# A change to a kernel

A Trainium2 kernel in raw Bass. Each change is traced through the code before it is run; then its result is given, and at the end why.

## The inputs

From the reference program:

~~~python
D_MODEL = 1024
BATCH = 1
SEQ = 256
DEPTH = 2
N_MIXERS = 2
N_A = (DEPTH + 1) // 2
N_B = DEPTH // 2
EPS = 1e-6
A_HEADS = 4
A_DQK = D_MODEL // 8
A_DV = D_MODEL // 4
A_CHUNK = 64
A_TOK = 2 * A_HEADS * A_DQK + 2 * A_HEADS * A_DV + 2 * A_HEADS
B_HEADS = 16
B_KV_HEADS = 2
B_GROUP = B_HEADS // B_KV_HEADS
B_HD = D_MODEL // 16
B_WINDOW = 128
B_BLOCK = 128
B_TOK = (B_HEADS + 2 * B_KV_HEADS) * B_HD
ROT_DIM = B_HD // 4
ROPE_THETA = 500000.0
N_MEM = 256
M_HEADS = 4
M_HD = D_MODEL // 8
M_Q = M_HEADS * M_HD
A_IN = A_TOK + M_Q
B_IN = B_TOK + M_Q
A_OUT = A_HEADS * A_DV + M_Q
B_OUT = B_HEADS * B_HD + M_Q
D_FF = 256 * ((8 * D_MODEL // 3 + 255) // 256)
HEAD_DIM = 64
BLOCK_Q = 128
NORM_EPS = 1e-6
MLA_HEADS = 8
MLA_Q_RANK = 256
MLA_KV_RANK = 128
MLA_NOPE = 64
MLA_ROPE = 32
MLA_V = 64
ROPE_BASE = 10000.0
DIFF_HEADS = 4
DIFF_QK = 64
DIFF_V = 2 * DIFF_QK
DIL_CONFIGS = ((128, 1), (512, 4), (2048, 16))
DIL_GROUPS = len(DIL_CONFIGS)
DIL_HEADS_PER_GROUP = 4
def setup_inputs(seed=0):
    out = dict(first_inputs(seed))
    for name, value in second_inputs(seed + 1).items():
        if name != "x":
            out[name + "_2"] = value
    return out
def setup_inputs(seed=0):
    import zlib
    import numpy as np
    out = dict(_drawn_inputs(seed))
    spreads = {}
    factors = {'mem_norm_g': 7.283,
     'xa_q_norm_g': 8.0,
     'xa_k_norm_g': 8.0,
     'a_h_norm_g': 2.908,
     'b_q_norm_g': 8.0,
     'b_k_norm_g': 8.0,
     'b_sinks': 38.272,
     'ev_cq_g_2': 5.752,
     'ev_ckv_g_2': 3.177,
     'ev_lam_k2_2': 34.456,
     'ffn_conv_b_2': 5.046,
     'ev_lam_q1_2': 8.0,
     'ev_lam_k1_2': 8.0,
     'ev_subln_g_2': 8.0,
     'ev_post_g_2': 3.341,
     'od_pre_g_2': 3.13,
     'od_post_g_2': 3.967,
     'ffn_post_g_2': 2.774}
    for name, (base, spread) in spreads.items():
        noise = np.random.default_rng([zlib.crc32(name.encode()), seed]).standard_normal(out[name].shape)
        drawn = base * np.exp(spread * noise) if base else spread * noise
        out[name] = __import__('jax').numpy.asarray(drawn.astype(out[name].dtype))
    for name, factor in factors.items():
        out[name] = (out[name] * factor).astype(out[name].dtype)
    return out
~~~

## The kernel

This version passes the check below. Parts that the changes do not touch are left out, as marked.

~~~python
from contextlib import ExitStack
import numpy as np
import concourse.bass as bass
from concourse import mybir
F32 = mybir.dt.float32
F32R = mybir.dt.float32r
I32 = mybir.dt.int32
ALU = mybir.AluOpType
ACT = mybir.ActivationFunctionType
AX = mybir.AxisListType.X
P = 128
D = 1024
T = 256
KD = D // P
# ... lines 15 to 22 left out
STAGE_UNITS = [
    ("mem", [16] * 4),
    ("ffn1_0", FFN_UNITS), ("mix_a", [16] * 14 + [12] * KD), ("ffn2_0", FFN_UNITS),
# ... lines 26 to 29 left out
OUT_TILES = {12: 1, 8: 1, 4: 2}
LATE_SCALED = ("mix_a", "ffn2_0", "ffn1_1", "mix_b", "ffn2_1", "mix_e", "mix_o")
# ... lines 32 to 37 left out
NORMS = ["mem", "ffn1_0", "mix_a", "ffn2_0", "ffn1_1", "mix_b", "ffn2_1",
# ... lines 39 to 41 left out
def split_below(split, c, cnt, upto):
    while cnt.split < min(upto, c.units):
        split(c, cnt.split, None)
        cnt.split += 1
def split_hi(c, u, turn):
# ... lines 47 to 50 left out
    if u >= SPLIT:
        c.act.wait_ge(c.unit_done, u - SPLIT + 1 + step)
    for s in (slice(0, n // 2), slice(n // 2, n)):
        c.act.activation(c.whi[:, slot, s], c.wraw[:, raw, s], ACT.Copy).then_inc(c.hi_ready, 1)
def split_lo(c, u, turn):
    step = 0 if turn is None else turn[0] * turn[1]
    raw, slot, n = u % RAW, u % SPLIT, SIZES[u]
    for half, s in enumerate((slice(0, n // 2), slice(n // 2, n))):
        c.dve.wait_ge(c.hi_ready, 2 * u + half + 1 + step * 2)
        last = c.dve.tensor_tensor(c.wlo[:, slot, s], c.wraw[:, raw, s], c.whi[:, slot, s].bitcast(F32), ALU.subtract)
    last.then_inc(c.lo_ready, 1)
def load_unit(c, u, turn):
    step = 0 if turn is None else turn[0] * turn[1]
    n = SIZES[u]
    if u >= RAW:
        c.sp.wait_ge(c.lo_ready, u - RAW + 1 + step)
    off = int(OFFSETS[u]) if turn is None else turn[0] * (turn[1] * n * P) + int(OFFSETS[u])
    src = c.stream[bass.ds(off, n * P)].rearrange("(p n) -> p n", p=P)
    c.sp.dma_start(c.wraw[:, u % RAW, 0:n], src).then_inc(c.raw_in[u % RAW], 16)
def load_stage(c, name, sizes):
    u, end = FIRST_UNIT[name], FIRST_UNIT[name] + len(sizes)
    while u < end:
# ... lines 73 to 76 left out
        if laps > 1:
            with c.sp.Fori(0, laps) as lap:
# ... lines 79 to 91 left out
        last = pe.matmul(out, a, b, start=start and i == 0, stop=stop and i == 2, skip_group_check=skip)
# ... lines 93 to 96 left out
def first_products_pe(c, cnt, bank, u, ready, late):
    for k in range(KD):
        if late and k == KD - 1:
            norm_sum_pe(c, cnt)
        c.pe.wait_ge(ready[0], ready[1] + k)
        for half in range(2):
            last = mm3(c.pe, bank[:, half * T:(half + 1) * T], *block(c, u, half * KD + k),
                       c.xhi[:, k, :], c.xlo[:, k, :], k == 0 and half == 0, k == KD - 1, skip=True)
    return last
def norm_sum_pe(c, cnt):
    cnt.sq += KD
    c.pe.wait_ge(c.sq_added, cnt.sq)
# ... lines 109 to 111 left out
        c.pe.wait_ge(c.hn_inv, cnt.hn)
    c.pe.matmul(c.ps_sum[:, 0:T], c.mean_d[:, :], c.acc[:, :], start=True, stop=True).then_inc(c.sum_done, 1)
    cnt.norm += 1
def act_step(c, cnt, ins):
    cnt.step += 1
    ins.then_inc(c.act_steps, 1)
    c.act.wait_ge(c.act_steps, cnt.step)
def logs_act(c):
    c.act.preload_act_table_set("natural_log_exp_and_others")
def inverse_root_act(c, cnt, dst, src):
    act_step(c, cnt, c.act.activation(dst, src, ACT.Ln, bias=c.eps[:, 0:1]))
    return c.act.activation(dst, dst, ACT.Exp, scale=-0.5)
def inverse_act(c, cnt):
    c.act.wait_ge(c.sum_done, cnt.norm + 1)
    inverse_root_act(c, cnt, c.inv[:, :], c.ps_sum[:, 0:T]).then_inc(c.inv_ready, 1)
    cnt.norm += 1
# ... lines 128 to 136 stand in the diff
        cnt.xn += 1
def normed_dve(c, cnt, src, gain):
    inverse_dve(c, cnt)
    for k in range(KD + 1):
        if k < KD:
            c.dve.scalar_tensor_tensor(c.xn[:, k, :], src[:, k, :], c.gains[:, gain + k:gain + k + 1],
                                       c.inv[:, :], ALU.mult, ALU.mult).then_inc(c.xn_ready, 1)
        if k:
            c.dve.wait_ge(c.xhi_ready, cnt.xn + k)
            c.dve.tensor_tensor(c.xlo[:, k - 1, :], c.xn[:, k - 1, :], c.xhi[:, k - 1, :].bitcast(F32),
                                ALU.subtract).then_inc(c.xlo_ready, 1)
    cnt.xn += KD
def tile(k, turn, tiles):
    return slice(k * T, (k + 1) * T) if turn is None else bass.ds(turn * (tiles * T) + k * T, T)
def ahead_hi_act(c, cnt, n, turn, step):
    s = tile(n, turn, 2)
    c.act.wait_ge(c.xn_ready, cnt.xn + n + 1 + step)
    c.act.activation(c.xhi2[:, s], c.xn2[:, s], ACT.Copy).then_inc(c.xhi_ready, 1)
def ahead_dve(c, gain, n, turn):
    s = tile(n, turn, 2)
    g = c.gains[:, gain + n:gain + n + 1] if turn is None else c.gains[:, bass.ds(turn * 2 + gain + n, 1)]
# ... lines 158 to 162 left out
def ffn_pe(c, cnt, name):
    pe, u0, g0 = c.pe, FIRST_UNIT[name], cnt.out
    late = name in LATE_SCALED
    if name != "ffn1_0" and not late:
        norm_sum_pe(c, cnt)
    def up(j, turn):
# ... lines 169 to 174 left out
        if j == 0:
            last = first_products_pe(c, cnt, bank, u, (c.xlo_ready, cnt.xn + 1), late)
        else:
            for half in range(2):
                for k in range(KD):
                    last = mm3(pe, bank[:, half * T:(half + 1) * T], *block(c, u, half * KD + k),
                               c.xhi[:, k, :], c.xlo[:, k, :], k == 0, k == KD - 1)
        last.then_inc(c.unit_done, 1)
# ... lines 183 to 193 left out
    def down(n, turn):
# ... lines 195 to 197 left out
        for half in range(2):
            u = u0 + 2 * n + half
            pe.wait_ge(c.lo_ready, u + 1 + step * 2)
            for i in range(NF // 2):
                k = half * (NF // 2) + i
# ... lines 203 to 206 left out
            last.then_inc(c.unit_done, 1)
    down(0, None)
    down(1, None)
    with pe.Fori(0, KD // 2 - 1) as lap:
        for n in range(2, 4):
            down(n, lap)
    cnt.out = g0 + KD
    cnt.xn += KD
    cnt.ffn += 1
def hidden_slice(turn, j):
    return slice(j * T, (j + 1) * T) if turn is None else bass.ds(turn * (4 * T) + j * T, T)
def tap(c, conv, j, side, which, turn):
    col = conv + (side * NF + j) * 4 + which
    return c.taps[:, col:col + 1] if turn is None else c.taps[:, bass.ds(turn * 16 + col, 1)]
def ffn_act(c, cnt, name, conv, after, ahead):
    act, u0, g0 = c.act, FIRST_UNIT[name], cnt.out
# ... lines 223 to 230 stand in the diff
        step = 0 if turn is None else turn * 4
        n = NF * cnt.ffn + j
        split_hi(c, u0 + j + 2, None if turn is None else (turn, 4))
        act.wait_ge(c.unit_done, u0 + j + 1 + step)
        act.activation(c.gate[:, j % 2, :], c.ps_gemm[:, (g0 + j) % 4, 0:T], ACT.Silu).then_inc(c.gate_ready, 1)
        act.wait_ge(c.bank_free, g0 + j + 1 + step)
        act.activation(c.hhi[:, hidden_slice(turn, j)], c.hid[:, j % 2, :], ACT.Copy).then_inc(c.hid_hi_ready, 1)
    def silu(j, step):
        if late:
            act.wait_ge(c.bank_free, g0 + j + 1 + step)
        else:
            act.wait_ge(c.conv_ready, NF * cnt.conv + j + 1 + step)
        act.activation(c.gate[:, j % 2, :], c.cv[:, j % 2, 0, :], ACT.Silu).then_inc(c.gate_ready, 1)
    def rounded(j, turn, step):
        act.wait_ge(c.hid_ready, NF * cnt.two + j + 1 + step)
        act.activation(c.hhi[:, hidden_slice(turn, j)], c.hid[:, j % 2, :], ACT.Copy).then_inc(c.hid_hi_ready, 1)
    def convolved(j, turn):
        step = 0 if turn is None else turn * 4
        split_hi(c, u0 + j + 2, None if turn is None else (turn, 4))
        if j:
            silu(j - 1, step)
        if not late:
            act.wait_ge(c.unit_done, u0 + j + 1 + step)
            if NF * cnt.two + j >= 2:
                act.wait_ge(c.hid_ready, NF * cnt.two + j - 1 + step)
        for side in range(0 if late else 2):
            act.activation(c.cv[:, j % 2, side, :], c.ps_gemm[:, (g0 + j) % 4, side * T:(side + 1) * T], ACT.Identity,
                           bias=tap(c, conv, j, side, 3, turn),
                           scale=tap(c, conv, j, side, 2, turn)).then_inc(c.tap_ready, 1)
        if j:
            rounded(j - 1, turn, step)
    if conv is None and not late:
# ... lines 263 to 267 left out
    else:
# ... lines 269 to 278 left out
        cnt.conv += not late
    logs_act(c)
    u0, g0 = u0 + NF, g0 + NF
    def output(n, turn):
        step = 0 if turn is None else turn * 2
        for half in range(1 if n == KD - 1 else 2):
            u = u0 + 2 * n + half + 2
            if u < c.units:
                split_hi(c, u, None if turn is None else (turn, 4))
        act.wait_ge(c.bank_free, g0 + n + 1 + step)
        if cnt.sq + n >= 2:
            act.wait_ge(c.sq_added, cnt.sq + n - 1 + step)
        act.activation(c.sq[:, n % 2, :], after[:, n * T:(n + 1) * T] if turn is None else
                       after[:, bass.ds(turn * (2 * T) + n * T, T)], ACT.Square).then_inc(c.sq_ready, 1)
        if ahead:
            ahead_hi_act(c, cnt, n, turn, step)
    with act.Fori(0, KD // 2 - 1) as lap:
        for n in range(2):
            output(n, lap)
    output(KD - 2, None)
    output(KD - 1, None)
    cnt.ffn += 1
    cnt.out += NF + KD
    cnt.sq += KD
    cnt.split = min(u0 + 2 * KD + 1, c.units)
    if ahead:
        cnt.xn += KD
    if conv is None:
        split_below(split_hi, c, cnt, u0 + 2 * KD + 2)
# ... lines 308 to 314 stand in the diff
        inverse_dve(c, cnt)
    def rest(j, turn):
        step = 0 if turn is None else turn * 4
        dve.wait_ge(c.hid_hi_ready, NF * cnt.ffn + j + 1 + step)
        s = hidden_slice(turn, j)
        dve.tensor_tensor(c.hlo[:, s], c.hid[:, j % 2, :], c.hhi[:, s].bitcast(F32),
                          ALU.subtract).then_inc(c.hid_lo_ready, 1)
    def gated(j, turn):
        step = 0 if turn is None else turn * 4
        split_lo(c, u0 + j + 2, None if turn is None else (turn, 4))
        dve.wait_ge(c.gate_ready, NF * cnt.ffn + j + 1 + step)
        dve.tensor_tensor(c.hid[:, j % 2, :], c.gate[:, j % 2, :], c.ps_gemm[:, (g0 + j) % 4, T:2 * T],
                          ALU.mult).then_inc(c.bank_free, 1)
        rest(j, turn)
    def gate(j, step):
        dve.wait_ge(c.gate_ready, NF * cnt.ffn + j + 1 + step)
        dve.tensor_tensor(c.hid[:, j % 2, :], c.gate[:, j % 2, :], c.cv[:, j % 2, 1, :], ALU.mult).then_inc(c.hid_ready, 1)
    def convolved(j, turn):
        step = 0 if turn is None else turn * 4
        m = NF * cnt.conv + j
        split_lo(c, u0 + j + 2, None if turn is None else (turn, 4))
# ... lines 336 to 338 left out
        if late:
            dve.wait_ge(c.unit_done, u0 + j + 1 + step)
# ... lines 341 to 344 left out
        for back in () if late else (1, 2):
            for side in range(2):
# ... lines 347 to 349 left out
                ins = dve.scalar_tensor_tensor(v, bank[:, side * T:(side + 1) * T - back],
                                               tap(c, conv, j, side, 2 - back, turn), v, ALU.mult, ALU.add)
# ... lines 352 to 355 left out
    if conv is None and not late:
        with dve.Fori(0, NF // 4) as lap:
            for j in range(4):
                gated(j, lap)
        for j in range(NF // 4 * 4, NF):
            gated(j, None)
    else:
        for j in range(4):
            convolved(j, None)
        with dve.Fori(0, NF // 4 - 1) as lap:
            for j in range(4, 8):
                convolved(j, lap)
        for j in range(NF // 4 * 4, NF):
            convolved(j, None)
        gate(NF - 1, 0)
        rest(NF - 1, None)
        cnt.conv += not late
# ... lines 373 to 379 stand in the diff
        dve.wait_ge(c.unit_done, u0 + 2 * n + 2 + step * 2)
        bank = c.ps_gemm[:, (g0 + n % 2) % 4, 0:T]
        s = slice(n * T, (n + 1) * T) if turn is None else bass.ds(turn * (2 * T) + n * T, T)
        if conv is None:
            ins = dve.scalar_tensor_tensor(c.x2[:, s], bank, 0.5, c.x2[:, s], ALU.mult, ALU.add)
        else:
            ins = dve.tensor_copy(c.xn2[:, s], bank)
        ins.then_inc(c.bank_free, 1)
        if ahead is not None:
            dve.wait_ge(c.bank_free, g0 + n + 1 + step)
            ahead_dve(c, ahead, n, turn)
        add_squares(c, cnt, n, n == 0 and turn is None, step)
        if ahead is not None:
            ahead_lo_dve(c, cnt, n, turn, step)
    output(0, None)
    output(1, None)
    with dve.Fori(0, KD // 2 - 2) as lap:
        for n in range(2, 4):
            output(n, lap)
    output(KD - 2, None)
    output(KD - 1, None)
# ... lines 401 to 407 stand in the diff
        split_below(split_lo, c, cnt, u0 + 2 * KD + 2)
def add_squares(c, cnt, n, first, step):
    c.dve.wait_ge(c.sq_ready, cnt.sq + n + 1 + step)
    if first:
        if cnt.norm:
            c.dve.wait_ge(c.sum_done, cnt.norm)
        ins = c.dve.tensor_copy(c.acc[:, :], c.sq[:, n % 2, :])
    else:
        c.dve.wait_ge(c.sq_added, cnt.sq + n + step)
        ins = c.dve.tensor_tensor(c.acc[:, :], c.acc[:, :], c.sq[:, n % 2, :], ALU.add)
    ins.then_inc(c.sq_added, 1)
def all_squares_act(c, cnt, src, written, value, step=1, ahead=False):
    for k in range(KD):
        c.act.wait_ge(written, value + step * k)
        if cnt.sq + k >= 2:
            c.act.wait_ge(c.sq_added, cnt.sq + k - 1)
        c.act.activation(c.sq[:, k % 2, :], src[:, k, :], ACT.Square).then_inc(c.sq_ready, 1)
        if ahead:
            ahead_hi_act(c, cnt, k, None, 0)
    cnt.sq += KD
    if ahead:
        cnt.xn += KD
def all_squares_dve(c, cnt):
    for k in range(KD):
# ... lines 432 to 437 stand in the diff
        if k < KD:
            c.dve.scalar_tensor_tensor(c.xn[:, k, :], c.xn[:, k, :], c.gains[:, gain + k:gain + k + 1],
                                       c.inv[:, :], ALU.mult, ALU.mult).then_inc(c.post_scaled, 1)
        if 0 < k <= KD:
            c.dve.wait_ge(c.post_scaled, KD * cnt.post + k)
            c.dve.tensor_tensor(c.x[:, k - 1, :], c.x[:, k - 1, :], c.xn[:, k - 1, :], ALU.add).then_inc(c.post_added, 1)
            if ahead is not None:
                c.dve.wait_ge(c.post_added, KD * cnt.post + k)
                ahead_dve(c, ahead, k - 1, None)
        if ahead is not None and 1 < k <= KD + 1:
            ahead_lo_dve(c, cnt, k - 2, None, 0)
        if k >= lag and cnt.post < 3:
            add_squares(c, cnt, k - lag, k == lag, 0)
    if ahead is not None:
        cnt.xn += KD
    split_below(split_lo, c, cnt, cnt.split + 1)
    cnt.post += 1
    cnt.sq += KD
def post_norm_act(c, cnt, ahead=False):
    inverse_act(c, cnt)
    if cnt.post == 3:
        return
    all_squares_act(c, cnt, c.x, c.post_added, KD * cnt.post + 1, ahead=ahead)
    split_below(split_hi, c, cnt, cnt.split + 1)
    cnt.post += 1
# ... lines 463 to 473 left out
def feature_tiles_pe(c, cnt, u, tiles, ks, x_hi, x_lo, ready=None, done=True, late=False):
    c.pe.wait_ge(c.lo_ready, u + 1)
    for t in range(tiles):
        if t % 2 == 0:
            bank = next_bank(c, cnt)
        if ready is not None and ks == KD:
            if t == 0:
                last = first_products_pe(c, cnt, bank, u, ready, late)
# ... lines 482 to 487 left out
    if done:
        last.then_inc(c.unit_done, 1)
def token_unit_pe(c, u, banks, width, ks, per, part, x_hi, x_lo, first_block=0):
    c.pe.wait_ge(c.lo_ready, u + 1)
    for tt in range(2):
        for j in range(per):
            k = part * per + j
# ... lines 495 to 498 left out
    last.then_inc(c.unit_done, 1)
def token_tiles_pe(c, cnt, u, units, width, ks, x_hi, x_lo, first_block=0):
    banks = [next_bank(c, cnt), next_bank(c, cnt)]
    for i in range(units):
        token_unit_pe(c, u + i, banks, width, ks, ks // units, i, x_hi, x_lo, first_block)
def split_for(split, c, cnt, u):
    split_below(split, c, cnt, u + 1 + SPLIT)
def take(c, cnt, u, dst, src_cols, scale=None, tt=None):
    split_for(split_lo, c, cnt, u)
    c.dve.wait_ge(c.unit_done, u + 1)
    src = bank_of(c, cnt.out)[:, src_cols] if not isinstance(src_cols, tuple) else src_cols[0](bank_of(c, cnt.out))
    if tt is not None:
        ins = c.dve.tensor_scalar(dst, src, c.inv_col[:, tt:tt + 1], None, ALU.mult)
    else:
        both = c.inv[:, :].unsqueeze(1).to_broadcast([P, 2, T])
        dst, src = (v.rearrange("p (k t) -> p k t", t=T) for v in (dst, src))
        if scale is None:
            ins = c.dve.tensor_tensor(dst, src, both, ALU.mult)
        else:
            ins = c.dve.scalar_tensor_tensor(dst, src, scale, both, ALU.mult, ALU.mult)
    ins.then_inc(c.bank_free, 1)
    cnt.out += 1
def copy_out(c, cnt, u, dst):
    split_for(split_lo, c, cnt, u)
    c.dve.wait_ge(c.unit_done, u + 1)
    c.dve.tensor_copy(dst, bank_of(c, cnt.out)).then_inc(c.bank_free, 1)
# ... lines 525 to 528 left out
        last = c.pe.transpose(c.ps_t[:, tt:tt + 1], c.inv[0:1, tt * P:(tt + 1) * P], c.ident[0:1, 0:1])
# ... lines 530 to 536 left out
def head_squares_act(c, cnt, src, ready, value):
# ... lines 538 to 540 left out
    c.act.activation(c.hsq[:, 0:src.shape[-1]], src, ACT.Square).then_inc(c.hn_sq, 1)
# ... lines 542 to 548 left out
def head_sum_pe(c, cnt, mean, width, parts=1):
# ... lines 550 to 554 left out
        last = c.pe.matmul(c.ps_sum[:, 0:width], mean[:, :], c.hsq[:, i * width:(i + 1) * width],
                           start=i == 0, stop=i == parts - 1)
# ... lines 557 to 569 left out
def prob_block(c, job, slot, b):
    if not job.differ:
        return c.ss[:, slot, b * P:(b + 1) * P]
    per = job.width // P
    h, k = divmod(b, per)
    return c.ss[:, slot, 2 * h * job.width + k * P:2 * h * job.width + (k + 1) * P]
def scores_pe(c, job, n, bank, part=None):
    half = -(-len(job.scores) // 2)
    maps = job.scores if part is None else job.scores[:half] if part == 0 else job.scores[half:]
# ... lines 579 to 587 left out
        last = c.pe.transpose(c.ps_t[:, b % 4 * P:(b % 4 + 1) * P], prob_block(c, job, n % 3, b), c.ident[:, :])
# ... lines 589 to 603 left out
        last = c.act.activation(e, e, ACT.Exp, bias=c.small[:, s, 16 + h:17 + h], accum_out=c.small[:, s, 32 + h:33 + h])
# ... lines 605 to 657 left out
def outputs_dve(c, cnt, job, n, bank):
# ... lines 659 to 666 left out
    else:
        c.dve.wait_ge(c.values_done, n + 1)
        dst, tiles = job.raw
        c.dve.tensor_copy(dst, bank[:, 0:tiles * P].rearrange("p (n t) -> p n t", t=P)).then_inc(c.values_taken, 1)
def attention_pe(c, cnt, jobs, after=None):
# ... lines 672 to 693 left out
def attention_act(c, cnt, jobs, after=None):
# ... lines 695 to 706 left out
def attention_dve(c, cnt, jobs, after=None):
# ... lines 708 to 731 left out
def query_gain_dve(c, cnt, gain):
    dve_step(c, cnt, c.dve.tensor_tensor(c.qk_gain[:, :], c.gains[:, gain:gain + 1], c.gains[:, gain + 1:gain + 2], ALU.mult))
# ... lines 734 to 742 left out
def project_pe(c, cnt, u0, ks, y_ready):
    c.pe.wait_ge(*y_ready)
    per = OUT_TILES[ks]
    for i in range(KD // per):
        feature_tiles_pe(c, cnt, u0 + i, per, ks, c.y_hi, c.y_lo)
def project_act(c, cnt, u0, ks, src, ahead=False):
    per = OUT_TILES[ks]
    wide = min(per, 2)
    for n in range(0, KD, wide):
        u = u0 + n // per
        split_below(split_hi, c, cnt, u + 3 if u < u0 + (KD - 1) // per else u + 2)
        cnt.out += 1
        for k in range(n, n + wide):
            c.act.wait_ge(c.bank_free, cnt.out)
            if cnt.sq >= 2:
                c.act.wait_ge(c.sq_added, cnt.sq - 1)
            c.act.activation(c.sq[:, k % 2, :], src[:, k, :], ACT.Square).then_inc(c.sq_ready, 1)
            cnt.sq += 1
            if ahead:
                ahead_hi_act(c, cnt, k, None, 0)
    if ahead:
        cnt.xn += KD
    if src is c.x:
        split_below(split_hi, c, cnt, u + 3)
def project_dve(c, cnt, u0, ks, post, ahead=None):
    per = OUT_TILES[ks]
# ... lines 769 to 775 stand in the diff
        if post:
            ins = c.dve.tensor_copy(c.xn2[:, s], bank)
        else:
            ins = c.dve.tensor_tensor(c.x2[:, s], c.x2[:, s], bank, ALU.add)
        ins.then_inc(c.bank_free, 1)
        cnt.out += 1
        for k in range(n, n + wide):
            if ahead is not None:
                c.dve.wait_ge(c.bank_free, cnt.out)
                ahead_dve(c, ahead, k, None)
            add_squares(c, cnt, k, k == 0, 0)
            if ahead is not None:
                ahead_lo_dve(c, cnt, k, None, 0)
    if not post:
        split_below(split_lo, c, cnt, u + 3)
    cnt.sq += KD
    if ahead is not None:
        cnt.xn += KD
def memory_pe(c, cnt):
    norm_sum_pe(c, cnt)
    feature_tiles_pe(c, cnt, 0, 2, KD, c.xhi, c.xlo, (c.xlo_ready, 1))
    cnt.xn += KD
    feature_tiles_pe(c, cnt, 1, 2, KD, c.xhi, c.xlo)
    banks = [next_bank(c, cnt), next_bank(c, cnt)]
    token_unit_pe(c, 2, banks, 4 * P, KD, KD // 2, 0, c.xhi, c.xlo)
    norm_sum_pe(c, cnt)
# ... lines 802 to 809 stand in the diff
    c.act.wait_ge(c.x_in, 16)
# ... lines 811 to 820 stand in the diff
    split_below(split_lo, c, cnt, 3)
    c.dve.wait_ge(c.x_in, 16)
# ... lines 823 to 828 stand in the diff
def mix_a_pe(c, cnt, a):
    pe, u0 = c.pe, FIRST_UNIT["mix_a"]
    for i in range(6):
        feature_tiles_pe(c, cnt, u0 + i, 2, KD, c.xhi, c.xlo, (c.xlo_ready, cnt.xn + 1) if i == 0 else None, late=True)
        if i == 1:
            inverse_columns_pe(c, cnt)
        if 1 <= i <= 4:
            head_sum_pe(c, cnt, c.mean_128, 2 * T)
    cnt.xn += KD
    gates = next_bank(c, cnt)
    for side in range(2):
        for k in range(KD):
            last = pe.matmul(gates[0:4, side * T:(side + 1) * T], c.w_gate[:, k, 4 * side:4 * side + 4], c.xn[:, k, :],
                             start=k == 0, stop=k == KD - 1)
    last.then_inc(c.gates_done, 1)
    jobs, n, banks = memory_jobs(c), cnt.job, []
# ... lines 845 to 863 left out
    for h in range(A_HEADS):
        last = pe.matmul(c.ps_s[:, h * T:(h + 1) * T], c.one_row[0:4, h, :], a.neg_m[0:4, :], start=True, stop=True)
# ... lines 866 to 887 left out
        last = pe.matmul(bank[:, h * P:(h + 1) * P], a.k[:, h, P:T], a.q[:, h, P:T], start=True, stop=True)
# ... lines 889 to 909 left out
def mix_a_act(c, cnt, a):
    act, u0 = c.act, FIRST_UNIT["mix_a"]
    inverse_act(c, cnt)
    act.dma_start(a.norm_gain, c.dram["a_norm"].to_broadcast([P, D])).then_inc(c.a_gain_in, 16)
    g0 = cnt.out
    for i in range(6):
        split_for(split_hi, c, cnt, u0 + i)
# ... lines 917 to 920 left out
        elif i < 4:
# ... lines 922 to 928 left out
    def unit(i):
        split_for(split_hi, c, cnt, u0 + 6 + i)
    def output_gates(chunk):
        act.wait_ge(c.inv_columns, cnt.columns)
        for tt in range(2):
            act.wait_ge(c.unit_done, u0 + 12 + 2 * chunk)
# ... lines 935 to 962 left out
    for tt in range(2):
        for h in range(A_HEADS):
# ... lines 965 to 968 left out
            act.activation(c.hsq[:, i % 2 * A_V:(i % 2 + 1) * A_V], bank_of(c, cnt.out)[:, 0:A_V], ACT.Square,
# ... lines 970 to 980 left out
def mix_a_dve(c, cnt, a, gain):
    dve, u0 = c.dve, FIRST_UNIT["mix_a"]
    inverse_dve(c, cnt)
    for i in range(6):
        dst, scale = ((c.mq, None), (a.q, P ** -0.5), (a.k, None))[i // 2]
        take(c, cnt, u0 + i, pair(dst, i % 2), slice(0, 2 * T), scale)
        if i == 0:
            query_gain_dve(c, cnt, c.g_xa[0])
        elif i < 3:
# ... lines 990 to 992 left out
        elif i < 5:
# ... lines 994 to 1001 left out
    dve_step(c, cnt, dve.tensor_scalar(a.gi[0:4, :], a.gi[0:4, :], c.gate_bias[0:4, 0:1], None, ALU.add))
    dve_step(c, cnt, dve.tensor_scalar(a.z[0:4, :], a.z[0:4, :], c.gate_bias[0:4, 1:2], None, ALU.add))
# ... lines 1004 to 1024 left out
    def unit(i):
        split_for(split_lo, c, cnt, u0 + 6 + i)
# ... lines 1027 to 1043 left out
        last = dve.tensor_scalar(a.w0[:, h, :], c.ps_s[:, h * T:(h + 1) * T], a.g_col[:, h:h + 1], 0.0, ALU.add, ALU.min)
    for h in range(A_HEADS):
        last = dve.tensor_scalar(a.w1[:, h, :], c.ps_s[:, h * T + P:(h + 1) * T], a.g_col[:, 4 + h:5 + h], 0.0,
                                 ALU.add, ALU.min)
# ... lines 1048 to 1100 left out
def space_b(c):
# ... lines 1102 to 1104 left out
    b.gain = rows.take(B_GROUPS * B_HD)
    b.qk = [room.take(B_GROUPS * B_HD).rearrange("p (h d) -> p h d", d=B_HD) for _ in range(2)]
    b.sq = rows.take(B_GROUPS * B_HD)
# ... lines 1108 to 1114 left out
    b.freq, b.half = room.take(B_ROT), room.take(2 * B_ROT)
# ... lines 1116 to 1136 left out
def mix_b_pe(c, cnt, b):
    pe, u0 = c.pe, FIRST_UNIT["mix_b"]
    for i in range(2):
        feature_tiles_pe(c, cnt, u0 + i, 2, KD, c.xhi, c.xlo, (c.xlo_ready, cnt.xn + 1) if i == 0 else None, late=True)
# ... lines 1141 to 1185 left out
def mix_b_act(c, cnt, b):
    act, u0 = c.act, FIRST_UNIT["mix_b"]
    inverse_act(c, cnt)
    for dst, src in ((b.gain, c.dram["b_gain"].to_broadcast([P, B_GROUPS * B_HD])), (b.mask, c.dram["b_mask"]),
                     (b.sinks, c.dram["b_sinks"].to_broadcast([P, 16])), (b.freq, c.dram["b_freq"].to_broadcast([P, B_ROT])),
                     (b.pos_raw, c.dram["positions"])):
        act.dma_start(dst, src).then_inc(c.b_in, 16)
    g0 = cnt.out
    jobs, n = memory_jobs(c), cnt.job
    def squares(tt):
# ... lines 1196 to 1198 left out
        act.activation(b.sq, b.qk[tt].rearrange("p h d -> p (h d)"), ACT.Square).then_inc(c.b_squares_ready, 1)
# ... lines 1200 to 1202 left out
    for i in range(2):
        split_for(split_hi, c, cnt, u0 + i)
# ... lines 1205 to 1207 left out
    split_for(split_hi, c, cnt, u0 + 2)
    head_inverse_act(c, cnt, 2 * T)
    split_for(split_hi, c, cnt, u0 + 3)
    act.wait_ge(c.b_angles_ready, 1)
    act.activation(b.sin[:, :], b.angle[:, :], ACT.Sin).then_inc(c.b_sines_ready, 1)
    act.activation(b.cos[:, :], b.half[:, :], ACT.Sin).then_inc(c.b_sines_ready, 1)
    logs_act(c)
    exps_act(c, jobs[0], n)
    split_for(split_hi, c, cnt, u0 + 4)
    exps_act(c, jobs[1], n + 1)
    split_for(split_hi, c, cnt, u0 + 5)
    turned_act(c, cnt, jobs[0], n, 0)
    split_below(split_hi, c, cnt, u0 + 8)
# ... lines 1221 to 1242 left out
    attention_act(c, cnt, window_jobs(c, b), lambda i: split_for(split_hi, c, cnt, u0 + 6))
    project_act(c, cnt, u0 + 7, 12, c.x, True)
def mix_b_dve(c, cnt, b, gain):
    dve, u0 = c.dve, FIRST_UNIT["mix_b"]
# ... lines 1247 to 1257 left out
    split_for(split_lo, c, cnt, u0 + 2)
# ... lines 1259 to 1268 left out
    dve_step(c, cnt, dve.tensor_scalar(b.half, b.angle, np.pi / 2, None, ALU.add))
    dve_step(c, cnt, dve.tensor_scalar(b.turns, b.half, np.pi, -TWO_PI, ALU.is_gt, ALU.mult))
    dve_step(c, cnt, dve.tensor_tensor(b.half, b.half, b.turns, ALU.add))
    dve_step(c, cnt, dve.tensor_scalar(b.half, b.half, 3.1415925, -3.1415925, ALU.min, ALU.max))
# ... lines 1273 to 1276 left out
    split_for(split_lo, c, cnt, u0 + 4)
# ... lines 1278 to 1281 left out
    split_below(split_lo, c, cnt, u0 + 8)
    for tt in range(2):
        dve.wait_ge(c.unit_done, u0 + 7)
# ... lines 1285 to 1291 left out
    for tt in range(2):
        x = b.qk[tt]
        dve.wait_ge(c.b_squares_ready, tt + 1)
        dve_step(c, cnt, dve.tensor_reduce(b.ss, b.sq.rearrange("p (h d) -> p h d", d=B_HD), AX, ALU.add))
# ... lines 1296 to 1298 left out
        dve_step(c, cnt, dve.tensor_tensor(x, x, b.gain.rearrange("p (h d) -> p h d", d=B_HD), ALU.mult))
        x1, x2 = x[:, :, 0:B_ROT], x[:, :, B_ROT:2 * B_ROT]
        cos, sin = (t[:, tt * B_ROT:(tt + 1) * B_ROT].unsqueeze(1).to_broadcast([P, B_GROUPS, B_ROT]) for t in (b.cos, b.sin))
        for dst, v, table in ((b.r[0], x1, cos), (b.r[1], x2, sin), (b.r[2], x2, cos), (b.r[3], x1, sin)):
            last = dve.tensor_tensor(dst, v, table, ALU.mult)
# ... lines 1304 to 1308 left out
    attention_dve(c, cnt, window_jobs(c, b), lambda i: split_for(split_lo, c, cnt, u0 + 6))
# ... lines 1310 to 1380 left out
def mix_e_pe(c, cnt, e):
    pe, u0 = c.pe, FIRST_UNIT["mix_e"]
    for i in range(7):
        feature_tiles_pe(c, cnt, u0 + i, 2 if i < 6 else 1, KD, c.xhi, c.xlo, (c.xlo_ready, cnt.xn + 1) if i == 0 else None, late=True)
# ... lines 1385 to 1388 left out
        elif i == 3:
# ... lines 1390 to 1411 left out
def mix_e_act(c, cnt, e):
    act, u0 = c.act, FIRST_UNIT["mix_e"]
    inverse_act(c, cnt)
    for dst, name in ((e.cos, "e_cos"), (e.sin, "e_sin"), (e.mask, "e_mask"), (e.alibi, "e_alibi"),
                      (e.lam[0:64, :], "e_lam")):
        act.dma_start(dst, c.dram[name]).then_inc(c.e_tables_in, 16)
# ... lines 1418 to 1421 left out
    split_for(split_hi, c, cnt, u0 + 1)
    head_squares_act(c, cnt, e.latent[:, 0:2, :].rearrange("p k t -> p (k t)"), c.bank_free, g0 + 1)
    split_for(split_hi, c, cnt, u0 + 2)
    head_inverse_act(c, cnt, T)
    head_squares_act(c, cnt, e.latent[:, 2, :], c.bank_free, g0 + 2)
    split_for(split_hi, c, cnt, u0 + 3)
# ... lines 1428 to 1430 left out
    split_for(split_hi, c, cnt, u0 + 4)
    latent_hi(2)
    split_below(split_hi, c, cnt, u0 + 12)
# ... lines 1434 to 1437 left out
    def after(i):
        split_for(split_hi, c, cnt, u0 + 10)
# ... lines 1440 to 1448 left out
def mix_e_dve(c, cnt, e, gain):
    dve, u0 = c.dve, FIRST_UNIT["mix_e"]
    inverse_dve(c, cnt)
    halves = (slice(0, B_HD), 0), (slice(B_HD, P), 1)
    def copies(u, pieces, late=True):
        split_below(split_lo, c, cnt, min(u + 3, u0 + 12))
        dve.wait_ge(c.unit_done, u + 1)
        bank = bank_of(c, cnt.out)
        for dst, rows, cols in pieces:
            src = bank[rows, cols]
            if not late:
                last = dve.tensor_copy(dst, src)
            elif cols == both:
                last = dve.tensor_tensor(dst.rearrange("p (k t) -> p k t", t=T), src.rearrange("p (k t) -> p k t", t=T),
                                         c.inv[rows, :].unsqueeze(1).to_broadcast([P, 2, T]), ALU.mult)
            else:
                last = dve.tensor_tensor(dst, src, c.inv[rows, :], ALU.mult)
# ... lines 1466 to 1511 left out
    for dst, table in ((e.qr, e.cos), (e.qs, e.sin)):
        bank = bank_of(c, cnt.out).rearrange("p (k t) -> p k t", t=T)
        dve.tensor_tensor(dst, bank, table.unsqueeze(1).to_broadcast([P, 2, T]), ALU.mult).then_inc(c.bank_free, 1)
# ... lines 1515 to 1526 left out
    def after(i):
        split_for(split_lo, c, cnt, u0 + 10)
# ... lines 1529 to 1569 left out
def mix_o_pe(c, cnt, o):
    pe, u0, g0 = c.pe, FIRST_UNIT["mix_o"], cnt.out
    for i in range(8):
        feature_tiles_pe(c, cnt, u0 + i, 2, KD, c.xhi, c.xlo, (c.xlo_ready, cnt.xn + 1) if i == 0 else None, late=True)
# ... lines 1574 to 1596 left out
    last = pe.matmul(bank, c.s_gt_t[:, :], k1.rearrange("p h t -> p (h t)"), start=True, stop=True)
# ... lines 1598 to 1609 left out
        last = pe.matmul(bank[rows, a + P:a + T], o.v[:, 1, v], a1[:, j, :], start=False, stop=True)
# ... lines 1611 to 1614 left out
def mix_o_act(c, cnt, o):
    act, u0, g0 = c.act, FIRST_UNIT["mix_o"], cnt.out
    inverse_act(c, cnt)
    for dst, name in ((o.bias0, "o_bias0"), (o.bias1, "o_bias1")):
        act.dma_start(dst, c.dram[name]).then_inc(c.o_tables_in, 16)
    split_for(split_hi, c, cnt, u0 + 3)
    act.wait_ge(c.o_abs_ready, 1)
    act_step(c, cnt, act.activation(o.arg, o.arg, ACT.Exp, scale=-1.0))
    split_for(split_hi, c, cnt, u0 + 4)
    act.activation(o.arg, o.arg, ACT.Ln, bias=1.0).then_inc(c.o_soft_ready, 1)
    split_for(split_hi, c, cnt, u0 + 8)
    act.wait_ge(c.bank_free, g0 + 14)
    act.activation(o.arg, o.arg, ACT.Exp).then_inc(c.o_exp_ready, 1)
    split_below(split_hi, c, cnt, u0 + 13)
# ... lines 1629 to 1632 left out
    attention_act(c, cnt, dilated_jobs(c, o), lambda i: split_for(split_hi, c, cnt, u0 + 11))
    project_act(c, cnt, u0 + 12, 4, c.xn)
def mix_o_dve(c, cnt, o, gain):
    dve, u0 = c.dve, FIRST_UNIT["mix_o"]
# ... lines 1637 to 1642 left out
    def keys(i, dst, h):
        split_for(split_lo, c, cnt, u0 + i)
        dve.wait_ge(c.unit_done, u0 + i + 1)
        bank = bank_of(c, cnt.out)
        for r in range(2):
            rows = slice(r * B_HD, (r + 1) * B_HD)
            last = dve.tensor_tensor(dst[rows, h + r:h + 4:2, :], bank[rows, :].rearrange("p (k t) -> p k t", t=T),
# ... lines 1650 to 1652 left out
    def values(chunk):
        split_below(split_lo, c, cnt, u0 + 11 + 2 * chunk)
        dve.wait_ge(c.unit_done, u0 + 10 + 2 * chunk)
# ... lines 1656 to 1698 left out
    attention_dve(c, cnt, dilated_jobs(c, o), lambda i: split_for(split_lo, c, cnt, u0 + 11))
# ... lines 1700 to 1724 left out
class Counts:
    def __init__(self):
        self.split = self.out = self.norm = self.sq = self.xn = self.ffn = self.two = self.conv = self.post = 0
        self.hn = self.hi = self.job = self.turn = self.yh = self.mem = self.step = self.columns = 0
# ... lines 1729 to 1759 left out
def build(nc, h):
    ctx = ExitStack()
    with ctx:
# ... lines 1763 to 1788 left out
        c.one_row, c.w_gate = cube(sb("one_row", 4 * P), P), cube(sb("w_gate", KD * 8), 8)
        c.inv_col = sb("inv_col", 2)
        c.gate_bias, c.eps = sb("gate_bias", 2), sb("eps", 1)
        c.acc, c.inv, c.sq = sb("acc", T), sb("inv", T), cube(sb("sq", 2 * T), T)
        c.hsq, c.hinv, c.small = sb("hsq", 2 * T), sb("hinv", 2 * T), cube(sb("small", 3 * 64), 64)
        c.qk_gain, c.neg_lambda = sb("qk_gain", 1), sb("neg_lambda", 1)
        c.work = sb("work", 4096)
        c.gate, c.hid = (c.work[:, i * 2 * T:(i + 1) * 2 * T].rearrange("p (a b) -> p a b", b=T) for i in range(2))
        c.cv = c.work[:, 4 * T:8 * T].rearrange("p (s a b) -> p s a b", s=2, b=T)
        c.ss, c.pt = c.work[:, 0:3 * 1024].rearrange("p (a b) -> p a b", b=1024), c.work[:, 3 * 1024:4 * 1024]
        c.room = sb("room", ROOM)
        c.mem = c.room[:, 0:KD * T].rearrange("p (a b) -> p a b", b=T)
        c.mem_y = 8
        ps_gemm = ctx.enter_context(nc.psum_tensor("ps_gemm", [P, 4 * BANK], F32))
        c.ps_gemm = cube(ps_gemm, BANK)
        c.ps_s = ctx.enter_context(nc.psum_tensor("ps_s", [P, 2 * BANK], F32))
        c.score_banks = c.ps_s, ps_gemm[:, 2 * BANK:4 * BANK]
        c.ps_t = ctx.enter_context(nc.psum_tensor("ps_t", [P, BANK], F32))
        c.ps_sum = ctx.enter_context(nc.psum_tensor("ps_sum", [P, BANK], F32))
        def sem(name):
            return ctx.enter_context(nc.semaphore(name))
        c.first_in = sem("first_in")
        c.const_in = sem("const_in")
        c.x_in = sem("x_in")
        c.mem_in = sem("mem_in")
        c.out_stored = sem("out_stored")
        c.unit_done = sem("unit_done")
        c.hi_ready = sem("hi_ready")
        c.lo_ready = sem("lo_ready")
        c.bank_free = sem("bank_free")
        c.sq_ready = sem("sq_ready")
        c.sq_added = sem("sq_added")
        c.sum_done = sem("sum_done")
        c.inv_ready = sem("inv_ready")
        c.inv_turned = sem("inv_turned")
        c.inv_columns = sem("inv_columns")
        c.zeroed = sem("zeroed")
        c.xn_ready = sem("xn_ready")
        c.xhi_ready = sem("xhi_ready")
        c.xlo_ready = sem("xlo_ready")
        c.post_scaled = sem("post_scaled")
        c.post_added = sem("post_added")
        c.gate_ready = sem("gate_ready")
        c.hid_ready = sem("hid_ready")
# ... lines 1833 to 1905 left out
        c.g_xa = [G_XA, G_XA + 2]
        c.dram = h
        gain = c.gain_of = {n: i * KD for i, n in enumerate(NORMS)}
        first = {"gains": c.gains, "mean_d": c.mean_d, "eps": c.eps}
        constants = {"mean_128": c.mean_128, "mean_256": c.mean_256, "taps": c.taps, "ident": c.ident, "s_le_t": c.s_le_t,
                     "s_gt_t": c.s_gt_t, "s_lt_t": c.s_lt_t, "ones": c.ones}
        c.constants = 16 * (len(constants) + 3)
        mix = mixers(c)
        views = {n: m[3](c) for n, m in mix.items()}
        order = [n for n, _ in STAGE_UNITS]
        stages = order
        following = dict(zip(order, order[1:] + [None]))
        stages = order if STOP is None else order[:order.index(STOP) + 1]
        c.stopped = sem("stopped")
        c.units = sum(len(s) for n, s in STAGE_UNITS if n in stages)
        block_ = ctx.enter_context(nc.Block())
# ... lines 1922 to 1927 stand in the diff
             zero_keys(c, "mix_o", (views["mix_o"].sk, views["mix_o"].k))
# ... lines 1929 to 1936 stand in the diff
            for name in stages[1:]:
                load_stage(c, name, dict(STAGE_UNITS)[name])
            if STOP is not None:
                sp.wait_ge(c.stopped, 1)
            if STOP is None:
             sp.wait_ge(c.post_added, 4 * KD)
            sp.dma_start(h["out"], c.x).then_inc(c.out_stored, 16)
            sp.wait_ge(c.out_stored, 16)
        def conv_of(name):
            return int(name[-1]) * 2 * NF * 4 if name.startswith("conv") else None
        @block_.tensor
        def _(pe):
            c.pe, cnt = pe, Counts()
            pe.wait_ge(c.first_in, 16 * len(first))
            for name in stages:
                if name == "mem":
                    memory_pe(c, cnt)
                elif name in mix:
                    mix[name][0](c, cnt, views[name])
                    if name in ("mix_e", "mix_o"):
                        norm_sum_pe(c, cnt)
                else:
                    ffn_pe(c, cnt, name)
                    if name.startswith("conv"):
                        norm_sum_pe(c, cnt)
        @block_.scalar
        def _(act):
# ... lines 1964 to 1974 stand in the diff
                if name == "mem":
                    memory_act(c, cnt)
                    act.wait_ge(c.const_in, c.constants)
                elif name in mix:
                    mix[name][1](c, cnt, views[name])
                    if name in ("mix_e", "mix_o"):
                        post_norm_act(c, cnt)
                else:
                    conv = conv_of(name)
                    ffn_act(c, cnt, name, conv, c.x2 if conv is None else c.xn2,
                            conv is None and following[name] in LATE_SCALED)
                    if conv is not None:
                        post_norm_act(c, cnt, following[name] in LATE_SCALED)
        @block_.vector
        def _(dve):
            c.dve, cnt = dve, Counts()
# ... lines 1991 to 1997 stand in the diff
                    if name in ("mix_e", "mix_o"):
                        post_norm_dve(c, cnt, gain[name + "_post"])
                else:
                    ahead = gain[following[name]] if following[name] in LATE_SCALED else None
                    conv = conv_of(name)
                    ffn_dve(c, cnt, name, conv, c.x, gain[name], ahead if conv is None else None)
                    if conv is not None:
                        post_norm_dve(c, cnt, gain[name + "_post"], ahead)
            if STOP is not None:
                dve.tensor_copy(c.qk_gain[:, :], c.eps[:, :]).then_inc(c.stopped, 1)
def columns(w, cols):
    ks, n = w.shape[0] // P, len(cols) // P
    return w[:, cols].reshape(ks, P, n, P).transpose(1, 2, 0, 3)
def tiles(w, cols, per):
    b = columns(w, cols)
    return [b[:, i:i + per].reshape(P, -1) for i in range(0, b.shape[1], per)]
def rows(w, cols, width, per):
    ks = w.shape[0] // P
    out = []
    for i in range(0, len(cols), width):
        b = w[:, cols[i:i + width]].reshape(ks, P, width).transpose(1, 0, 2)
        out += [b[:, k:k + per].reshape(P, -1) for k in range(0, ks, per)]
# ... lines 2020 to 2027 left out
def pair_heads(first, count, width):
    half = count // 2
    return np.concatenate([first + width * i + np.arange(width) for j in range(half) for i in (j, j + half)])
def column_tile(v):
    return v.reshape(-1, P).T
def pack(i):
    units = []
    w = i["mem_w_kv"]
    units += tiles(w, np.arange(512), 2) + rows(w, np.arange(512, 1024), 512, 4)
    units += ffn_units(i["ffn1_w_in"][0], i["ffn1_w_out"][0])
    w = i["a_w_in"][0]
    tok = 3080
    units += tiles(w, np.r_[tok:tok + 512, 0:1024], 2) + rows(w, np.arange(1024, 3072), 512, 4)
    units += out_units(i["a_w_out"][0])
    units += ffn_units(i["ffn2_w_in"][0], i["ffn2_w_out"][0])
    units += ffn_units(i["ffn1_w_in"][1], i["ffn1_w_out"][1])
    w = i["b_w_in"][0]
    heads = pair_heads(0, 16, 64)
    units += tiles(w, np.arange(1280, 1792), 2) + rows(w, heads, 512, 4) + rows(w, np.arange(1024, 1280), 256, 8)
    units += out_units(i["b_w_out"][0][np.r_[heads, 1024:1536]])
    units += ffn_units(i["ffn2_w_in"][1], i["ffn2_w_out"][1])
# ... lines 2049 to 2051 left out
    units += tiles(w, cols[:12 * P], 2) + tiles(w, cols[12 * P:], 1) + rows(w, np.arange(1440, 1952), 512, 4)
    q = 96 * np.arange(8)[:, None]
    cols = np.r_[(q + np.arange(64)).ravel(), (q + 64 + np.arange(32)).ravel(), (q + 64 + turn).ravel()]
    units += tiles(i["ev_w_uq_2"][0], cols, 8)
    kv = 128 * np.arange(8)[:, None]
    w = i["ev_w_ukv_2"][0]
    units += [np.concatenate([w[:, (kv + np.arange(64)).ravel()], w[:, (kv + 64 + np.arange(64)).ravel()]], axis=1)]
    units += out_units(i["ev_w_out_2"][0])
    units += ffn_units(i["ffn_w_up_2"][0], i["ffn_w_down_2"][0])
    w = i["od_w_in_2"][0]
    units += tiles(w, np.r_[2304:2816, 0:1536], 2) + rows(w, np.r_[1536:2304, 2816:3072], 512, 4)
    units += out_units(i["od_w_out_2"][0])
    units += ffn_units(i["ffn_w_up_2"][1], i["ffn_w_down_2"][1])
    assert [u.shape[1] for u in units] == SIZES
    out = {"stream": np.concatenate([np.ascontiguousarray(u).reshape(-1) for u in units])}
# ... lines 2067 to 2074 left out
    out["w_gate"] = i["a_w_in"][0][:, 3072:3080].reshape(KD, P, 8).transpose(1, 0, 2)
    out["gate_bias"] = i["a_gate_b"][0].reshape(2, 4).T
    out["a_norm"] = i["a_h_norm_g"]
    out["x"] = i["x"][0].reshape(T, KD, P).transpose(2, 1, 0)
    out["mem"] = i["mem"][0].reshape(T, KD, P).transpose(2, 1, 0)
# ... lines 2080 to 2089 left out
    out["one_row"] = np.repeat(np.eye(4)[:, :, None], P, axis=2)
    out.update(tables(i))
    return {k: np.ascontiguousarray(v if v.dtype.kind in "iu" else v.astype(np.float32)) for k, v in out.items()}
def kernel(**inputs):
# ... lines 2094 to 2096 left out
    packed = pack({k: np.asarray(v) for k, v in inputs.items()})
    handles = {k: nc.dram_tensor(f"in_{k}_dram", v.shape, mybir.dt.from_np(v.dtype), kind="ExternalInput").ap()
               for k, v in packed.items()}
    handles["out"] = nc.dram_tensor("out_dram", (P, KD, T), F32, kind="ExternalOutput").ap()
    build(nc, handles)
    r = run_bass_kernel_spmd(nc, [{f"in_{k}_dram": v for k, v in packed.items()}], core_ids=[0])
    return np.asarray(r.results[0]["out_dram"]).transpose(2, 1, 0).reshape(1, T, D)
~~~

## The check

Each version is built for the chip and then run in the instruction-level simulator with its race detector on. The run must end, and the outputs must be finite and agree with the reference within bounds. A version can fail by a data race, a semaphore race, a deadlock, NaN or inf, wrong values, a read of memory that it has not written, or a refusal by the build. The simulator fills memory that was never written with NaN and refuses most reads of bytes that still belong to an earlier tile.

## Change 1, to the kernel above

~~~diff
--- before.py
+++ after.py
@@ -128,9 +128,10 @@
 def inverse_dve(c, cnt):
     cnt.norm += 1
     c.dve.wait_ge(c.inv_ready, cnt.norm)
-def normed_act(c, cnt, inverse=True):
-    if inverse:
-        inverse_act(c, cnt)
+def normed_act(c, cnt):
+    inverse_act(c, cnt)
+    rounded_act(c, cnt)
+def rounded_act(c, cnt):
     for k in range(KD):
         c.act.wait_ge(c.xn_ready, cnt.xn + 1)
         c.act.activation(c.xhi[:, k, :], c.xn[:, k, :], ACT.Copy).then_inc(c.xhi_ready, 1)
@@ -223,8 +224,8 @@
     late = name in LATE_SCALED
     if late:
         inverse_act(c, cnt)
-    else:
-        normed_act(c, cnt, name != "ffn1_0")
+    elif name != "ffn1_0":
+        normed_act(c, cnt)
     split_below(split_hi, c, cnt, u0 + 2)
     act.preload_act_table(ACT.Silu)
     def gated(j, turn):
@@ -308,7 +309,7 @@
 def ffn_dve(c, cnt, name, conv, src, gain, ahead):
     dve, u0, g0 = c.dve, FIRST_UNIT[name], cnt.out
     late = name in LATE_SCALED
-    if not late:
+    if not late and name != "ffn1_0":
         normed_dve(c, cnt, src, gain)
     split_below(split_lo, c, cnt, u0 + 2)
     if late:
@@ -373,7 +374,7 @@
     u0, g0 = u0 + NF, g0 + NF
     def output(n, turn):
         step = 0 if turn is None else turn * 2
-        for half in range(1 if n == KD - 1 else 2):
+        for half in range(2 if n < KD - 1 else 1 if conv is None else 0):
             u = u0 + 2 * n + half + 2
             if u < c.units:
                 split_lo(c, u, None if turn is None else (turn, 4))
@@ -401,7 +402,7 @@
     cnt.ffn += 1
     cnt.out += NF + KD
     cnt.sq += KD
-    cnt.split = min(u0 + 2 * KD + 1, c.units)
+    cnt.split = min(u0 + 2 * KD + (conv is None), c.units)
     if ahead:
         cnt.xn += KD
     if conv is None:
@@ -432,6 +433,7 @@
         add_squares(c, cnt, k, k == 0, 0)
     cnt.sq += KD
 def post_norm_dve(c, cnt, gain, ahead=None):
+    split_below(split_lo, c, cnt, cnt.split + 1)
     inverse_dve(c, cnt)
     lag = 3
     for k in range(KD + lag):
@@ -769,7 +771,8 @@
     wide = min(per, 2)
     for n in range(0, KD, wide):
         u = u0 + n // per
-        split_below(split_lo, c, cnt, u + 3 if u < u0 + (KD - 1) // per else u + 2)
+        last = u0 + (KD - 1) // per
+        split_below(split_lo, c, cnt, min(u + 3, last + 1) if post else u + 3 if u < last else u + 2)
         c.dve.wait_ge(c.unit_done, u + 1)
         bank = bank_of(c, cnt.out)[:, 0:wide * T]
         s = slice(n * T, (n + wide) * T)
@@ -802,8 +805,13 @@
     token_unit_pe(c, 3, banks, 4 * P, KD, KD // 2, 1, c.xhi, c.xlo)
     c.pe.wait_ge(c.const_in, c.constants)
 def memory_act(c, cnt):
-    c.act.wait_ge(c.mem_in, 16)
-    all_squares_act(c, cnt, c.mem, c.mem_in, 16, 0)
+    for k in range(0, KD, 2):
+        c.act.wait_ge(c.mem_in, 8 * k + 16)
+        for i in (k, k + 1):
+            if i >= 2:
+                c.act.wait_ge(c.sq_added, i - 1)
+            c.act.activation(c.sq[:, i % 2, :], c.mem[:, i, :], ACT.Square).then_inc(c.sq_ready, 1)
+    cnt.sq += KD
     split_below(split_hi, c, cnt, 1)
     normed_act(c, cnt)
     split_below(split_hi, c, cnt, 3)
@@ -811,10 +819,12 @@
     all_squares_act(c, cnt, c.x, c.x_in, 16, 0)
     split_below(split_hi, c, cnt, 4)
     inverse_act(c, cnt)
-    split_for(split_hi, c, cnt, 3)
+    split_below(split_hi, c, cnt, 5)
+    c.act.wait_ge(c.unit_done, 4)
+    rounded_act(c, cnt)
+    split_below(split_hi, c, cnt, 6)
     cnt.out += 4
-    c.act.wait_ge(c.unit_done, 4)
-def memory_dve(c, cnt, gain):
+def memory_dve(c, cnt, gain, x_gain):
     all_squares_dve(c, cnt)
     split_below(split_lo, c, cnt, 1)
     normed_dve(c, cnt, c.mem, gain)
@@ -823,6 +833,8 @@
     all_squares_dve(c, cnt)
     for i in range(2):
         copy_out(c, cnt, i, pair(c.mem_k, i))
+    split_below(split_lo, c, cnt, 5)
+    normed_dve(c, cnt, c.x, x_gain)
     for mt in range(2):
         copy_out(c, cnt, 3, c.mem_v[:, mt, :])
 A_HEADS, A_V = 4, 256
@@ -1922,6 +1934,12 @@
         @block_.gpsimd
         def _(pool):
             c.pool = pool
+            pool.wait_ge(c.x_in, 16)
+            for name, dst in constants.items():
+                pool.dma_start(dst[:, :], h[name]).then_inc(c.const_in, 16)
+            pool.dma_start(c.w_gate[:, :, :], h["w_gate"]).then_inc(c.const_in, 16)
+            pool.dma_start(c.one_row[0:4, :, :], h["one_row"]).then_inc(c.const_in, 16)
+            pool.dma_start(c.gate_bias[0:4, :], h["gate_bias"]).then_inc(c.const_in, 16)
             if "mix_e" in stages:
              zero_keys(c, "mix_e", (views["mix_e"].kr, views["mix_e"].dk, views["mix_e"].kn))
             if "mix_o" in stages:
@@ -1929,8 +1947,10 @@
         @block_.sync
         def _(sp):
             c.sp = sp
-            sp.dma_start(c.mem, h["mem"]).then_inc(c.mem_in, 16)
+            for k in range(0, KD, 2):
+                sp.dma_start(c.mem[:, k:k + 2, :], h["mem"][:, k:k + 2, :]).then_inc(c.mem_in, 16)
             load_unit(c, 0, None)
+            sp.wait_ge(c.mem_in, 8 * KD)
             sp.dma_start(c.x, h["x"]).then_inc(c.x_in, 16)
             for u in range(1, len(dict(STAGE_UNITS)["mem"])):
                 load_unit(c, u, None)
@@ -1964,11 +1984,6 @@
             c.act, cnt = act, Counts()
             for name, dst in first.items():
                 act.dma_start(dst[:, :], h[name]).then_inc(c.first_in, 16)
-            for name, dst in constants.items():
-                act.dma_start(dst[:, :], h[name]).then_inc(c.const_in, 16)
-            act.dma_start(c.w_gate[:, :, :], h["w_gate"]).then_inc(c.const_in, 16)
-            act.dma_start(c.one_row[0:4, :, :], h["one_row"]).then_inc(c.const_in, 16)
-            act.dma_start(c.gate_bias[0:4, :], h["gate_bias"]).then_inc(c.const_in, 16)
             logs_act(c)
             act.wait_ge(c.first_in, 16 * len(first))
             for name in stages:
@@ -1991,7 +2006,7 @@
             dve.wait_ge(c.first_in, 16 * len(first))
             for name in stages:
                 if name == "mem":
-                    memory_dve(c, cnt, gain["mem"])
+                    memory_dve(c, cnt, gain["mem"], gain["ffn1_0"])
                     dve.wait_ge(c.const_in, c.constants)
                 elif name in mix:
                     mix[name][2](c, cnt, views[name], gain[name])
~~~

### Trace

1. Hunks in order.
- `normed_act` is divided; the rounding loop becomes `rounded_act` (xn, xhi, `xn_ready`, `xhi_ready`).
- `ffn_act` and `ffn_dve` skip the norm for `ffn1_0`.
- `ffn_dve.output` drops its last `split_lo` for conv stages, and `cnt.split` falls by one to match.
- `post_norm_dve` gains a split before `inverse_dve`.
- `project_dve` caps its split at `last + 1` when `post`.
- `memory_act` squares mem in pairs on `mem_in` values 16, 32, 48, 64, then rounds x after `unit_done` 4.
- `memory_dve` norms x before the two copies of unit 3.
- The pool queue issues the constants after `x_in`; the scalar queue no longer does.
- The sync queue loads mem as four DMAs on `mem_in`, and waits for 64 before loading x.
- `memory_dve` receives the gain of `ffn1_0`.

2. SPLIT stands in a left-out line. The printed uses fit 2: `split_hi` waits `u - SPLIT + 1`, and the ffn loop splits `u0 + j + 2` beside unit j. With 2, the old `split_for(split_hi, c, cnt, 3)` reached 6, and the new calls reach 5 and then 6. The totals agree.

3. Does the moved x norm hang? PE runs unit 2, then `norm_sum_pe`, then unit 3. That sum needs `sq_added` 16, which the second `all_squares_dve` supplies before any new wait.
- ACT finishes `inverse_act` and splits unit 4, which waits `unit_done` 3. PE gives that after unit 2.
- DVE's `split_below(split_lo, c, cnt, 5)` covers unit 4, and unit 3 is already split by `copy_out` of unit 1. PE can therefore finish unit 3.
- `normed_dve` writes xn tile 0, and ACT rounds it after `unit_done` 4. DVE waits `xhi_ready` 9, then writes xlo.
- `copy_out` for unit 3 needs hi of unit 5, which ACT makes after `rounded_act`. That loop needs only `xn_ready` 9 to 16, all produced inside `normed_dve`.
No cycle forms.

4. Can the x norm overwrite operands still in use? PE reads xhi and xlo of mem through unit 3. ACT writes xhi only after `c.act.wait_ge(c.unit_done, 4)`, and DVE writes each xlo tile only after the matching `xhi_ready`. Overwriting xn is safe against ACT's reads as well: DVE waited `xhi_ready` 8 for the mem tiles in the first `normed_dve`. `c.x` was awaited through `x_in`, and `c.inv` through `inv_ready` 2. The counters reach xn 16 on ACT and DVE. PE has 8 and waits 9 to 16 in `first_products_pe`, which is right.

5. PSUM at unit 3: units 0 and 1 take one bank each, and the token tiles take two more. None needs a bank freed by the delayed copies. PE cannot start `ffn1_0` products into a used bank without its own bank wait; the lines of that wait are left out, but the copies still increment `bank_free` in the same order.

6. Conv split counts: the old code ended at `u0 + 2*KD + 1`, and post added 1, giving +2. The new code ends at +0, and post adds 1 twice, again +2. At n = 6 the halves give units u0+14 and u0+15; n = 7 gives none. The first post split is unit u0+16, whose hi ACT makes in `output(7)` as `u0 + 14 + 0 + 2`. In the last stage the cap `c.units` leaves nothing to split.

7. Project with `post`: the old DVE reached last+2, then last+3. The new one reaches last+1, then +2 and +3. ACT's hi of unit last+1 comes from its `u + 2` in the last trip, before it waits for that trip's bank. PE needs only units up to last for the projection, and `min(u + 3, last + 1)` covers them. Delaying lo also does not expose whi: ACT rewrites a slot only after `unit_done` of its former unit, which needed its lo.

8. Constants on the pool queue: eleven DMAs with plain fp32 copies, eight from the dictionary and three extra, matching `len(constants) + 3`. PE, ACT and DVE wait for the full `c.constants` at the end of mem. The memory stage uses `mean_d`, gains and eps, which belong to `first`. No dtype cast or transpose appears. Delaying `zero_keys` only delays `zeroed`, and no printed pool input depends on it.

9. The mem load: four DMAs go out back to back, each `.then_inc(c.mem_in, 16)`, with no wait between them. ACT does `c.act.wait_ge(c.mem_in, 8 * k + 16)`: k=0 waits 16, k=2 waits 32, k=4 waits 48, k=6 waits 64. Do 16 counts mean that pair 0 landed? The Trainium skill's DMA page says completion is not FIFO per issuing engine, and that each engine posts its own +1. With two DMAs in flight on one semaphore, early completions of the later one can fill the count for the earlier one. Here, 15 increments of DMA 0 and one of DMA 1 meet the first wait while one engine's partitions of tile 0 are still stale. The waits for 32 and 48 have the same fault.

10. Does anything else order them? Unit 0's load uses `raw_in[0]`. `sp.wait_ge(c.mem_in, 8 * KD)` stands after all four issues, so it orders only x. ACT's Square reads `c.mem[:, i, :]` directly after the partial wait. Only k=6, at 64, is a full total. The DVE read of mem in `normed_dve` comes after `inv_ready`, hence after 64, and is safe. Streamed weights use one semaphore per raw slot, which avoids this pattern; the old mem load was a single DMA.

11. Ranking: no deadlock, legality fault or wrong count was found. The fault of steps 9 and 10 comes at the very start: a wait met by increments of different DMAs, with an unordered read of mem behind it. The semaphore is the cause, so a semaphore race is forecast ahead of the data race it allows. The remaining doubt is whether the detector treats DMAs of one queue as completing in order.

Verdict before the run: it fails with a semaphore race (chance of passing: 27 in 100).

### Result

The version failed with a semaphore race.

~~~text
SemaphoreRace: Activation (I-9709) waits for semaphore $103 mem_in >= 16, which can be met by SP (I-83) (incremented it to 16) and also by SP (I-86) (incremented it to 64): on hardware the wait may pass after either.
~~~

## Trying a fix

Step 9 found this. Activation (I-9709) is the k = 0 wait for `mem_in` >= 16; I-83, reaching 16, and I-86, reaching 64, match the first and fourth mem loads. Each pair needs its own semaphore, so no other load can satisfy its wait.

~~~diff
--- before.py
+++ after.py
@@ -807,5 +807,5 @@
 def memory_act(c, cnt):
     for k in range(0, KD, 2):
-        c.act.wait_ge(c.mem_in, 8 * k + 16)
+        c.act.wait_ge(c.mem_in[k // 2], 16)
         for i in (k, k + 1):
             if i >= 2:
@@ -1823,5 +1823,5 @@
         c.const_in = sem("const_in")
         c.x_in = sem("x_in")
-        c.mem_in = sem("mem_in")
+        c.mem_in = [sem(f"mem_in_{k}") for k in range(KD // 2)]
         c.out_stored = sem("out_stored")
         c.unit_done = sem("unit_done")
@@ -1949,7 +1949,8 @@
             c.sp = sp
             for k in range(0, KD, 2):
-                sp.dma_start(c.mem[:, k:k + 2, :], h["mem"][:, k:k + 2, :]).then_inc(c.mem_in, 16)
+                sp.dma_start(c.mem[:, k:k + 2, :], h["mem"][:, k:k + 2, :]).then_inc(c.mem_in[k // 2], 16)
             load_unit(c, 0, None)
-            sp.wait_ge(c.mem_in, 8 * KD)
+            for k in range(KD // 2):
+                sp.wait_ge(c.mem_in[k], 16)
             sp.dma_start(c.x, h["x"]).then_inc(c.x_in, 16)
             for u in range(1, len(dict(STAGE_UNITS)["mem"])):
~~~

Each of the four semaphores receives one DMA's 16 and every wait asks for all of it. ACT still squares pair by pair; SP still holds x until all four pairs have landed. Three more semaphores are needed, and `$103` does not show how many remain free. A left-out use of `c.mem_in` would break, and a later fault may have been hidden; both seem unlikely, since the split counts and the moved x norm hold up on recount. Chance of passing: 85 in 100.

The patched version passed the check.

The run confirms that four separate semaphores, each waited to its full 16, close the reported race, and it showed no further fault. That no left-out line uses `c.mem_in` was a guess, which the passing run bears out. The patch cures the fault: the loads still go out together, ACT still squares pair by pair, and x still waits for all four pairs. It costs three semaphores. The patched version was not run on a chip.

## Why change 1 failed

A wait on a shared semaphore proves that the DMAs it counts have landed only when every increment that it does not count is ordered after the wait or after the increments that it counts; a wait for the total leaves none uncounted. Here nothing orders the four loads' increments, and the waits for 16, 32 and 48 leave some uncounted. The Trainium skill's DMA page describes how two DMAs in flight on one semaphore fill each other's count, beside the rule that completion is not FIFO per issuing engine. Before the change, one DMA loaded mem and ACT waited for its full 16. A chip would be harmed by that page's rule: `Square` could read stale bytes. Not run on a chip.

The trace in hindsight. The trace's forecast was right. Step 9 decided it, with its values 16, 32, 48 and 64 correct, and step 10 rightly cleared the wait at 64.

Step 7 is false where it says ACT's hi of unit last+1 comes "from its `u + 2` in the last trip": the trip before, u = last - 1, already calls `split_below` with u + 3 = last + 2, which includes unit last+1. Step 10 is false in "it orders only x": the later `load_unit` calls also stand behind that wait.

Step 2 inferred SPLIT, step 5 left the bank wait unseen, and step 8's `zero_keys` claim rests on unprinted lines. The result settles step 11's doubt: the checker does not take DMAs of one queue as completing in order. The trace named no second fault, and the run of the patched version showed none.

To carry over. When one DMA is divided into several on the same semaphore, check every wait below their combined total: unless the pieces that it does not count are ordered after the wait or after the pieces that it counts, it does not show that a particular piece has landed. A separate semaphore for each piece in flight, waited to its full 16, does.
